# A change to a kernel

A Trainium2 kernel in raw Bass. Each change is traced through the code before it is run; then its result is given, and at the end why.

## The inputs

From the reference program:

~~~python
D_MODEL = 2048
BATCH = 1
SEQ = 256
DEPTH = 1
CTX_LEN = 256
GRID_W = 64
ATTN_HEADS = 8
ATTN_HEAD_DIM = 64
ATTN_VALUE_DIM = 2 * ATTN_HEAD_DIM
ATTN_WIDTH = ATTN_HEADS * ATTN_VALUE_DIM
QK_WIDTH = 2 * ATTN_HEADS * ATTN_HEAD_DIM
ROPE_THETA = 10000.0
Q_BLOCK = 128
POOL_WINDOWS = (2, 4, 8, 16)
POOL_GROUPS = len(POOL_WINDOWS)
POOL_WIDTH = D_MODEL // 2
POOL_GROUP_DIM = POOL_WIDTH // POOL_GROUPS
N_BRANCHES = 2
D_FF = 4 * D_MODEL
EPS = 1e-6
Q_OFF = 0
K_OFF = Q_OFF + QK_WIDTH
V_OFF = K_OFF + QK_WIDTH
P_OFF = V_OFF + ATTN_WIDTH
G_OFF = P_OFF + POOL_WIDTH
IN_WIDTH = G_OFF + N_BRANCHES * D_MODEL
DEPTH_2 = 2
N_MIXERS = 3
HEAD_DIM = 64
ROPE_DIM = HEAD_DIM // 4
ROPE_THETA_2 = 500000.0
NORM_EPS = 1e-5
A_HEADS = D_MODEL // HEAD_DIM
A_KV_HEADS = A_HEADS // 8
A_GROUP = A_HEADS // A_KV_HEADS
A_WIDTH = A_HEADS * HEAD_DIM
A_KV_WIDTH = A_KV_HEADS * HEAD_DIM
A_IN = 2 * A_WIDTH + 2 * A_KV_WIDTH
A_WINDOW = 128
A_QBLOCK = 128
B_HEADS = D_MODEL // HEAD_DIM
def setup_inputs(seed=0):
    out = dict(first_inputs(seed))
    for name, value in second_inputs(seed + 1).items():
        if name != "x":
            out[name + "_2"] = value
    return out
def setup_inputs(seed=0):
    import zlib
    import numpy as np
    out = dict(_drawn_inputs(seed))
    spreads = {}
    factors = {'q_norm_w': 4.414,
     'k_norm_w': 3.638,
     'lambda_q1': 8.0,
     'lambda_q2': 3.935,
     'norm_w_2': 8.0,
     'final_norm_w_2': 2.784,
     'a_sinks_2': 8.0,
     'b_cmp_k_pos_2': 8.0,
     'b_cmp_k_w1_2': 3.632,
     'b_cmp_k_w2_2': 3.637,
     'b_cmp_v_pos_2': 6.603}
    for name, (base, spread) in spreads.items():
        noise = np.random.default_rng([zlib.crc32(name.encode()), seed]).standard_normal(out[name].shape)
        drawn = base * np.exp(spread * noise) if base else spread * noise
        out[name] = __import__('jax').numpy.asarray(drawn.astype(out[name].dtype))
    for name, factor in factors.items():
        out[name] = (out[name] * factor).astype(out[name].dtype)
    return out
~~~

## The kernel

This version passes the check below. Parts that the changes do not touch are left out, as marked.

~~~python
from contextlib import ExitStack
import concourse.bass as bass
import concourse.mybir as mybir
import numpy as np
F32, F32R, I32 = mybir.dt.float32, mybir.dt.float32r, mybir.dt.int32
ACT = mybir.ActivationFunctionType
ALU = mybir.AluOpType
AX = mybir.AxisListType
P = 128
D = 2048
KT = D // P
NW = 512
UK = 4
L = 256
T = L // P
HEADS1, VD = 8, 128
W1 = 1024
EPS1, EPS2 = 1e-6, 1e-5
LAM_INIT = 0.8 - 0.6
HD = 64
KVG = 4
# ... lines 22 to 29 left out
UNIT, GROUP = {}, {}
UNITS = _g = 0
for _name, _nu, _ng in PHASES:
    UNIT[_name], GROUP[_name] = UNITS, _g
# ... lines 34 to 41 left out
RMS = {"rows": 0, "att1": 4, "mlp": 28, "a": 29, "b": 30, "final": 31}
# ... lines 43 to 54 left out
    before = sum(tiles[:n]) // 2
# ... lines 56 to 58 left out
def dit_kernel(nc, a, out):
    ctx = ExitStack()
    sb = lambda n, s, d=F32: ctx.enter_context(nc.sbuf_tensor(n, s, d))
    sem = lambda n: ctx.enter_context(nc.semaphore(n))
# ... lines 63 to 76 left out
    res3, rows3 = v3(res, D), v3(rows, D)
# ... lines 78 to 85 left out
    silu_c = sb("silu_c", [P, 2, KT])
    mean, rstd, neghalf = sb("mean", [P, 12]), sb("rstd", [P, 12]), sb("neghalf", [P, 12])
# ... lines 88 to 102 left out
    junk = big[:, 4096:6144]
# ... lines 104 to 126 left out
    hid = v3(rows[:, 0:2048], W1)
    q2, z2 = v3(big[:, 0:4096], D), v3(big[:, 4096:8192], D)
# ... lines 129 to 135 left out
    kTw = z2[0:HD, 0, 0:1024]
    kdup = z2[:, 0, 1024:2048].rearrange("p (t g n) -> p t g n", t=T, g=KVG)
    kcT = z2[:, 1, 0:1024]
    cmpv = z2[0:NC, 1, 0:256]
    cmpk_g, cmpv_g = cols1[0:HD, 0:NC], modcol[0:NC, :]
    v_g = z2[:, 1, 256:512].rearrange("p (w t n) -> p w t n", w=2, t=T)
    blkT = z2[:, 1, 1024:1984].rearrange("p (l g c) -> p l g c", l=16, g=KVG)
    w1c = v3(rows, 256)
    w2c = qkv[:, 8192:8448].rearrange("p (w k n) -> p w k n", w=2, k=2)
    hx, hy, hz = sm[0:60, 0, :], sm[0:60, 1, :], sm[0:60, 2, :]
    hT = v3(qkv[:, 6144 + 768:6144 + 888], 60)
    rope_t = [qkv[:, 8448 + 128 * n:8448 + 128 * (n + 1)] for n in range(4)]
    causal, windowed = tab[:, 0:384], tab[:, 384:640]
# ... lines 149 to 154 stand in the diff
    sm_b = [sm_a[0], [sm3[h // 4][:, h % 4, :] for h in range(HG)]]
    otmp = z2[:, 1, 512:1024]
    fin_w = big[:, 0:2048]
    acc = ctx.enter_context(nc.psum_tensor("acc", [P, 4, NW], F32))
    turn = ctx.enter_context(nc.psum_tensor("turn", [P, 2, NW], F32))
# ... lines 160 to 162 left out
    raw_in = [sem(f"raw_in{i}") for i in range(4)]
    hi_ready, lo_ready = sem("hi_ready"), sem("lo_ready")
    units_used = sem("units_used")
    acc_freed = sem("acc_freed")
    turned = sem("turned")
    hi_rounded, xt_ready = sem("hi_rounded"), sem("xt_ready")
    act_chain, dve_chain = sem("act_chain"), sem("dve_chain")
# ... lines 170 to 176 stand in the diff
    pe_passed, act_passed, dve_passed, pool_passed = (sem(n) for n in ("pe_passed", "act_passed", "dve_passed", "pool_passed"))
    lam_sum, half_set = sem("lam_sum"), sem("half_set")
    pool_in, pooled, pooled_copied = sem("pool_in"), sem("pooled"), sem("pooled_copied")
    slab_ready, slab_turned, slabT_ready = sem("slab_ready"), sem("slab_turned"), sem("slabT_ready")
# ... lines 181 to 187 stand in the diff
    probs_turned, out2, out2_taken = (sem(n) for n in ("probs_turned", "out2", "out2_taken"))
    probsT_ready = sem("probsT_act"), sem("probsT_dve")
    cmp_w_in, dup_ready, cmp_turned, cmp_copied, blk_ready, hid_ready = (sem(n) for n in (
        "cmp_w_in", "dup_ready", "cmp_turned", "cmp_copied", "blk_ready", "hid_ready"))
    gelu_x, gelu_arg, gelu_tanh, gelu_done, hT_turned, hT_ready, cmp_out, cmp_stored = (sem(n) for n in (
        "gelu_x", "gelu_arg", "gelu_tanh", "gelu_done", "hT_turned", "hT_ready", "cmp_out", "cmp_stored"))
    gate_ready, values_ready, gated, fin_in, out_sent = sem("gate_ready"), sem("values_ready"), sem("gated"), sem("fin_in"), sem("out_sent")
# ... lines 195 to 197 left out
    def chained(eng, signal):
        count = [0, 0]
        def link(ins, i=None):
            count[0] += 1
            ins.then_inc(signal, 1)
            eng.wait_ge(signal, plus(count[0], count[1], i))
        def looped(per, turns):
            count[1] = per
            start = count[0]
            def end():
                assert count[0] - start == per, (count[0] - start, per)
                count[0], count[1] = start + per * turns, 0
# ... lines 210 to 213 left out
    def _(sp):
        def load(u, src, i=None, per=0):
            if not (u < 4 and i is None):
                sp.wait_ge(lo_ready, plus(2 * (u - 3), 2 * per, i))
            sp.dma_start(raw[:, u % 4], src.rearrange("(k p) n -> p k n", p=P)).then_inc(raw_in[u % 4], 16)
# ... lines 219 to 224 left out
        with sp.Fori(1, 8) as j:
            for k in range(4):
                sp.wait_ge(lo_ready, 8 * j + 2 * (k - 3))
# ... lines 228 to 235 left out
        for half, c0 in ((0, 2 * D), (1, 5 * D)):
            with sp.Fori(0, 2) as j:
                for k in range(4):
                    up = (a["w_a_up"], a["w_b_up"])[k // 2]
                    u = UNIT["up"] + 24 * half + 3 * k
                    load(u, up[(k % 2) * 512:(k % 2 + 1) * 512, bass.ds(half * W1 + j * NW, NW)], j, 12)
                    for n in range(2):
                        m = 2 * k + n
                        load(u + 1 + n, a["w_mod"][(m % 4) * 512:(m % 4 + 1) * 512,
                                                   bass.ds(c0 + j * W1 + (m // 4) * NW, NW)], j, 12)
        column_blocks("wo", a["w_o"], 0, 4)
        with sp.Fori(0, 8) as e:
            for n in range(2):
                for k in range(4):
                    load(UNIT["mlp"] + 4 * n + k,
                         a["w_ff1"][k * 512:(k + 1) * 512, bass.ds(e * W1 + n * NW, NW)], e, 16)
            for n in range(4):
                for k in range(2):
                    load(UNIT["mlp"] + 8 + 2 * n + k,
                         a["w_ff2"][bass.ds(e * W1 + k * 512, 512), n * NW:(n + 1) * NW], e, 16)
        column_blocks("a_in", a["a_w_in"], 0, 5)
        column_blocks("a_z", a["a_w_in"], 0, 4, c0=D + 2 * KVG * HD)
        column_blocks("a_out", a["a_w_out"], 0, 4)
        column_blocks("b_att", a["b_w_in"], 0, 4, c0=D)
# ... lines 260 to 268 stand in the diff
        pool.dma_start(rows3, a["ctx"].rearrange("(t p) n -> p t n", p=P)).then_inc(rows_in, 16)
        pool.dma_start(res3, a["x"].rearrange("(t p) n -> p t n", p=P)).then_inc(rows_in, 16)
        small = [
            (sel[:, :], a["c_sel"]),
            (vec2[V_NORM1:V_NORM2, :], a["norm_attn_w"].rearrange("(r n) -> r n", n=P)),
# ... lines 274 to 285 left out
        for dst, src in small:
            slow = {"allow_slow_non_contiguous": True} if dst.dtype == I32 else {}
            pool.dma_start(dst, src, **slow).then_inc(params_in, 16)
        pool.wait_ge(half_set, 1)
        def root(n, width, i=None, per=0):
            pool.wait_ge(mean_ready, plus(n + 1, per, i))
            pool.tensor_tensor(rstd[:, 0:width], mean[:, 0:width], neghalf[:, 0:width], ALU.pow).then_inc(rstd_ready, 1)
# ... lines 293 to 305 left out
        pool.dma_start(ga_b, a["b_mod"][2 * D:3 * D].partition_broadcast(P)).then_inc(bias_in, 16)
        pool.dma_start(gm_b, a["b_mod"][5 * D:6 * D].partition_broadcast(P)).then_inc(bias_in, 16)
        pool.dma_start(tab[:, 0:672], a["c_masks"]).then_inc(masks_in, 16)
        pool.wait_ge(acc_freed, GROUP["wo"])
        pool.dma_start(res3, a["x"].rearrange("(t p) n -> p t n", p=P)).then_inc(x_in, 16)
        root(RMS["mlp"], 2)
        root(RMS["a"], 2)
        def queries(n, g):
            apart(pool, q_turned, 1 + plus(4 * n, 4, g), pool_passed)
            pool.tensor_copy(qs, q2[:, :, bass.ds(g * NW, NW)]).then_inc(qs_ready, 1)
        pool.wait_ge(roped, 1)
        with pool.Fori(0, KVG) as g:
            queries(0, g)
            apart(pool, out2, 2 + plus(4 * ROUND_A, 8, g), pool_passed)
            pool.tensor_copy(v_g[:, 0], kv_a[:, :, bass.ds(256 + g * HD, HD)]).then_inc(values_ready, 1)
# ... lines 321 to 340 left out
        pool.dma_start(fin_w, a["final_norm_w"].partition_broadcast(P)).then_inc(fin_in, 16)
        root(RMS["final"], 2)
    @block.scalar
    def _(act):
        for signal in (head_sq, exp1):
            act.sem_inc(signal, 1)
        link, looped = chained(act, act_chain)
        def split_halves(first, n, i=None, per=0):
            for k, half in ((h // 2, h % 2) for h in range(first, first + n)):
                if k < UNITS:
                    if half == 0:
                        act.wait_ge(raw_in[k % 4], plus(16 * (k // 4 + 1), 4 * per, i))
                    if k >= 2:
                        act.wait_ge(units_used, plus(2 * k - 3 + half, 2 * per, i))
                    on = slice(half * UK // 2, (half + 1) * UK // 2)
                    act.activation(whi[:, k % 2, on], raw[:, k % 4, on], ACT.Copy).then_inc(hi_ready, 1)
        def split(u, n, i=None, per=0):
            split_halves(2 * u, 2 * n, i, per)
# ... lines 359 to 361 left out
        def group_done(last, i=None, per=0):
            act.wait_ge(units_used, plus(2 * last + 2, 2 * per, i))
        def banks(g):
            return acc[:, 2 * (g % 2):2 * (g % 2) + 2, :]
        def build(g, k, dst, scale=None, shift=None, i=None, per=0):
# ... lines 367 to 369 left out
            if scale is None:
                act.activation(out2, bank, ACT.Copy).then_inc(hi_rounded, 1)
# ... lines 372 to 375 left out
            else:
# ... lines 377 to 382 left out
                act.activation(out2, mtmp[:, g % 2, :], ACT.Copy).then_inc(hi_rounded, 1)
# ... lines 384 to 388 left out
        act.activation(cols1[:, :], aux[:, 0, 0:P], ACT.Copy).then_inc(cols_ready, 1)
        act.wait_ge(cols_ready, 1)
        act.activation(silu_c[:, :, :].rearrange("p c k -> p (c k)"), cols1[:, 96:128], ACT.Silu).then_inc(silu_exp, 1)
        split(0, 2)
        u0 = UNIT["mod1"]
        act.wait_ge(rows_in, 32)
        with act.Fori(0, 4) as i:
            act.activation(junk, arena[:, bass.ds(i * D, D)], ACT.Square, accum_out=lam[:, 6:7]).then_inc(sumsq_ready, 1)
            for n in range(2):
# ... lines 398 to 401 left out
                act.activation(modrow1[0:4, n, :], acc[0:4, 2 * n, :], ACT.Copy).then_inc(acc_freed, 1)
        act.wait_ge(setup_turned, 2)
        act.activation(cols2[:, :], aux[:, 0, 0:V_END], ACT.Copy).then_inc(cols_ready, 1)
# ... lines 405 to 412 left out
        u0 = UNIT["ctx"]
        with act.Fori(0, 2) as i:
            for n in range(2):
                split(u0 + 4 * n + 2, 4, i, 8)
                group_done(u0 + 4 * n + 3, i, 8)
                act.activation(kv_out[:, i, 2:4, n * NW:(n + 1) * NW], banks(n), ACT.Copy).then_inc(acc_freed, 1)
        for g in range(8):
            build(BUILD["x"] + g, 2 * g, xhi, lambda k: scale_x[:, k:k + 1], lambda k: shift_x[:, k:k + 1])
        u0 = UNIT["in"]
        dst = [qk6[:, 0:2, :], qk6[:, 2:4, :], v1[:, 0:2, :], u_rows]
        for g in range(8):
# ... lines 424 to 427 left out
            act.activation(dst[g // 2][:, :, (g % 2) * NW:(g % 2 + 1) * NW], banks(g), ACT.Copy).then_inc(acc_freed, 1)
# ... lines 429 to 432 left out
        u0, g0 = UNIT["att"], GROUP["att"]
        with act.Fori(0, HEADS1) as h:
            act.wait_ge(slab_turned, 1 + (h + 1))
            act.activation(slabT, aux_flat[:, 0:768], ACT.Copy).then_inc(slabT_ready, 1)
# ... lines 437 to 442 left out
            def copy_probs(t):
                act.wait_ge(attn_turned, plus(t + 1, T, h))
                act.activation(probT, aux[:, 0, :], ACT.Copy).then_inc(attnT_ready, 1)
            def copy_output(t):
                act.wait_ge(head_out, plus(t + 1, T, h))
                act.activation(orow[:, t, :], aux[:, 1, 0:VD], ACT.Copy).then_inc(head_sq, 1)
# ... lines 449 to 457 left out
            group_done(u0 + 6, h, 8)
            act.activation(gates[:, :, bass.ds(h * NW, NW)], banks(0), ACT.Tanh, scale=0.5).then_inc(acc_freed, 1)
            act.wait_ge(modcol_ready, 1 + plus(4, 1, h))
            group_done(u0 + 7, h, 8)
            act.activation(modrow2[0:4, :], acc[0:4, 2, :], ACT.Copy).then_inc(modrow_ready, 1)
# ... lines 463 to 468 left out
        u0 = UNIT["up"]
        with act.Fori(0, 4) as i:
            split(u0 + 2, 6, i, 12)
            for n in range(2):
                if n == 0:
                    act.wait_ge(modcol_ready, 1 + plus(12, 1, i))
                group_done(u0 + 5 + 6 * n, i, 12)
                act.activation(modrow3[0:4, n, :], turn[0:4, n, :], ACT.Copy).then_inc(modrow_ready, 1)
# ... lines 477 to 484 stand in the diff
            def relu(n):
                group_done(u0 + 4 * n + 3, e, 16)
                act.activation(hid[:, :, n * NW:(n + 1) * NW], banks(n), ACT.Relu).then_inc(acc_freed, 1)
            def hidden(g):
                build(b0 + g, 2 * g, hhi, i=e, per=4)
# ... lines 490 to 505 left out
        def mean_squares():
            for t in range(T):
                act.activation(rows3[:, t], res3[:, t], ACT.Square, accum_out=lam[:, 6 + t:7 + t]).then_inc(sumsq_ready, 1)
# ... lines 509 to 517 left out
        u0 = UNIT["a_in"]
        for g in range(4):
# ... lines 520 to 528 left out
            if g == 0:
                act.wait_ge(norm_ready, 1)
            scaled(q2[:, :, g * NW:(g + 1) * NW], banks(g), ACT.Copy, norm_q).then_inc(acc_freed, 1)
        split_halves(2 * (u0 + 18), 8)
        group_done(u0 + 16 + 3)
        scaled(kv_a, banks(0), ACT.Copy, norm).then_inc(acc_freed, 1)
        def turn_keys(n, dst):
            act.wait_ge(kT_turned, n + 1)
            act.activation(dst, turn_flat[0:HD, :], ACT.Copy).then_inc(kT_ready, 1)
# ... lines 538 to 553 left out
        def copy_probs(r, g, per, p, keys):
# ... lines 555 to 557 left out
            act.activation(pT[0:n, p % 2, 0:w], turn[0:n, p % 2, 0:w], ACT.Copy).then_inc(probsT_ready[0], 1)
# ... lines 559 to 567 left out
        def gate(u0, g):
            apart(act, units_used, plus(2 * u0 + 8, 8, g), act_passed)
            scaled(q2[:, :, bass.ds(g * NW, NW)], banks(1), ACT.Tanh, norm_half).then_inc(gate_ready, 1)
# ... lines 571 to 582 left out
        u0, g0 = UNIT["b_att"], GROUP["b_att"]
        for n in range(4):
# ... lines 585 to 593 left out
            if n == 0:
                act.wait_ge(norm_ready, 2)
            if n < 3:
                scaled(kv6[:, :, n * NW:(n + 1) * NW], banks(g0 + n), ACT.Copy, norm).then_inc(acc_freed, 1)
            else:
                scaled(gate_b, banks(g0 + 3)[:, :, 0:B_GATES], ACT.Sigmoid, norm).then_inc(acc_freed, 1)
        def step(kind, n):
            if kind == "turn":
                act.wait_ge(cmp_turned, n + 1)
                act.activation(kcT, turn_flat, ACT.Copy).then_inc(cmp_copied, 1)
            elif kind == "hidden":
                act.wait_ge(hid_ready, n + 1)
                act.activation(hx, aux[0:60, 0, 0:256], ACT.Copy).then_inc(gelu_x, 1)
                act.wait_ge(gelu_arg, n + 1)
                act.activation(hy, hy, ACT.Tanh, scale=0.7978845608028654).then_inc(gelu_tanh, 1)
            elif kind == "turn_hidden":
                act.wait_ge(hT_turned, n + 1)
                act.activation(hT, v3(aux[:, 1, 0:120], 60), ACT.Copy).then_inc(hT_ready, 1)
            elif kind == "out":
                act.wait_ge(cmp_out, n + 1)
                if n == 0:
                    act.activation(cmpk[:, :], aux[0:HD, 0, 0:60], ACT.Copy).then_inc(cmp_stored, 1)
                else:
                    act.activation(cmpv, aux[0:NC, 0, 0:256], ACT.Copy).then_inc(cmp_stored, 1)
            else:
                turn_keys(n, (kTs, kTw)[n - 1])
        for u in range(16):
# ... lines 621 to 623 left out
            if u % 4 == 3:
                group_done(u0 + 16 + u)
                scaled(q2[:, :, u // 4 * NW:(u // 4 + 1) * NW], banks(g0 + u // 4), ACT.Copy, norm_q).then_inc(acc_freed, 1)
        with act.Fori(0, KVG) as g:
            queries(4, g, "b_z")
            rounds(ROUND_B, KEYS_B, g, sm_b, "b_z")
# ... lines 630 to 638 stand in the diff
            dve.sem_inc(signal, n)
        link, looped = chained(dve, dve_chain)
        bc = lambda ap, shape: ap.to_broadcast(shape)
        def split_halves(first, n, i=None, per=0):
            for k, half in ((h // 2, h % 2) for h in range(first, first + n)):
                if k < UNITS:
                    on = slice(half * UK // 2, (half + 1) * UK // 2)
                    dve.wait_ge(hi_ready, plus(2 * k + 1 + half, 2 * per, i))
                    dve.tensor_tensor(wlo[:, k % 2, on], raw[:, k % 4, on], whi[:, k % 2, on].bitcast(F32), ALU.subtract)\
                       .then_inc(lo_ready, 1)
        def split(u, n, i=None, per=0):
            split_halves(2 * u, 2 * n, i, per)
# ... lines 651 to 653 left out
        def group_done(last, i=None, per=0):
            dve.wait_ge(units_used, plus(2 * last + 2, 2 * per, i))
        def banks(g):
            return acc[:, 2 * (g % 2):2 * (g % 2) + 2, :]
        def build(g, k, hi, lo, scale=None, shift=False, i=None, per=0):
# ... lines 659 to 663 left out
            elif scale is None:
                dve.tensor_tensor(flat(lo), bank, flat(hi).bitcast(F32), ALU.subtract).then_inc(xt_ready, 1)
            else:
                for n in range(2):
                    ins = dve.scalar_tensor_tensor(lo[:, k + n, :], bank[:, n * L:(n + 1) * L], scale(k + n),
                                                   hi[:, k + n, :].bitcast(F32), ALU.mult, ALU.subtract)
                ins.then_inc(xt_ready, 1)
        def left_operand_of_conditions():
            sc = silu_c[:, :, :].rearrange("p c k -> p k c")
# ... lines 673 to 688 stand in the diff
        u0 = UNIT["mod1"]
        with dve.Fori(0, 4) as i:
            end = looped(0, 4)
            split(u0 + 2, 4, i, 8)
            dve.wait_ge(sumsq_ready, i + 1)
            dve.tensor_scalar(mean[:, 0:1], lam[:, 6:7], 1.0 / D, EPS1, ALU.mult, ALU.add).then_inc(mean_ready, 1)
            split(u0 + 6, 2, i, 8)
            dve.wait_ge(rstd_ready, i + 1)
            part = arena[:, bass.ds(i * D, D)]
            dve.tensor_scalar(part, part, rstd[:, 0:1], None, ALU.mult).then_inc(normed, 1)
            split(u0 + 8, 2, i, 8)
            dve.wait_ge(modcol_ready, 1 + (i + 1))
            dve.tensor_copy(modcol[:, bass.ds(i * 16, 16)], aux[:, 1, 0:16]).then_inc(modcol_taken, 1)
# ... lines 702 to 705 left out
        for c, (sc, sh) in enumerate(((scale_x, shift_x), (scale_ctx, shift_ctx))):
            link(dve.tensor_tensor(sc[:, :], mc[:, c, 16:32], cols1[:, 16:32], ALU.add))
            ins = dve.scalar_tensor_tensor(sc[:, :], sc[:, :], 1.0, cols2[:, V_NORM1:V_NORM1 + KT], ALU.add, ALU.mult)
            link(ins)
            ins = dve.tensor_tensor(sh[:, :], mc[:, c, 0:16], cols1[:, 0:16], ALU.add)
# ... lines 711 to 733 left out
        for part in (6.28125, 0.0019350051879882812, 3.0199159819567e-07):
# ... lines 735 to 738 left out
        dve.tensor_scalar(angk, angk, -1.0, float(np.float32(np.pi / 2)), ALU.mult, ALU.add).then_inc(sin_arg, 1)
# ... lines 740 to 750 left out
        def prepare(h, i, root):
            src = qk6[:, :, bass.ds(h * P, P)]
            link(dve.tensor_tensor(slab2, src, src, ALU.mult), i)
            link(dve.tensor_reduce(mean[:, 0:12], slab2.rearrange("p s (c d) -> p (s c) d", c=2), AX.X, ALU.add), i)
            dve.tensor_scalar(mean[:, 0:12], mean[:, 0:12], 1.0 / HD, EPS1, ALU.mult, ALU.add).then_inc(mean_ready, 1)
            dve.wait_ge(rstd_ready, root)
# ... lines 757 to 765 left out
            dve.tensor_tensor(slab, slab, slab2, ALU.add).then_inc(slab_ready, 1)
        prepare(0, None, RMS["att1"] + 1)
        u0 = UNIT["att"]
        def head(h, i, last=False):
# ... lines 770 to 778 left out
            def output(t):
# ... lines 780 to 783 left out
                dve.tensor_scalar(mean[:, 0:1], mean[:, 0:1], 1.0 / VD, EPS1, ALU.mult, ALU.add).then_inc(mean_ready, 1)
                dve.wait_ge(rstd_ready, plus(root, 3, h))
# ... lines 786 to 803 left out
            dve.tensor_copy(modcol[:, bass.ds(h * 8, 8)], acc[:, 3, 0:8]).then_inc(modcol_taken, 1)
# ... lines 805 to 816 left out
        dve.tensor_tensor(shift_x[:, :], mc[:, 0, 0:16], cols1[:, 48:64], ALU.add).then_inc(cond_ready, 1)
        dve.wait_ge(bias_in, 32)
        for half, gate in enumerate((ga_b, gm_b)):
            u0 = UNIT["up"] + 24 * half
            with dve.Fori(0, 2) as i:
                end = looped(1, 2)
                split(u0 + 2, 10, i, 12)
                group_done(u0 + 9, i, 12)
                cols = bass.ds(half * W1 + i * NW, NW)
                for n, (dst, g) in enumerate(((upa, cols), (upb, bass.ds(D + half * W1 + i * NW, NW)))):
                    for t in range(T):
                        ins = dve.scalar_tensor_tensor(dst[:, t, :], gates[:, t, g], 1.0, acc[:, 2 * n + t, :], ALU.add, ALU.mult)
                    ins.then_inc(acc_freed, 1) if n == 0 else link(ins, i)
                dve.tensor_tensor(rows3[:, :, cols], upa, upb, ALU.add).then_inc(acc_freed, 1)
                split(u0 + 12, 2, i, 12)
                dve.wait_ge(modcol_ready, 1 + plus(13 + 2 * half, 1, i))
                part = gate[:, bass.ds(i * W1, W1)]
                dve.tensor_tensor(part, aux_flat, part, ALU.add).then_inc(modcol_taken, 1)
# ... lines 835 to 837 left out
        dve.wait_ge(x_in, 16)
        u0, g0 = UNIT["wo"], GROUP["wo"]
        with dve.Fori(0, 2) as i:
            end = looped(2, 2)
            for n in range(2):
                split(u0 + 4 * n + 2, 4, i, 8)
                group_done(u0 + 4 * n + 3, i, 8)
                cols = bass.ds(i * W1 + n * NW, NW)
# ... lines 846 to 853 stand in the diff
        link(dve.memset(yacc, 0.0))
        norm_a = lambda k: cols2[:, V_NORM_A + k:V_NORM_A + k + 1]
        norm_b = lambda k: cols2[:, V_NORM_B + k:V_NORM_B + k + 1]
        def quarter(e, u0, g0, b0, s0, last=False):
            def square(n):
                dve.wait_ge(acc_freed, plus(g0 + n + 1, 6, e))
                part = hid[:, :, n * NW:(n + 1) * NW]
                dve.tensor_tensor(part, part, part, ALU.mult).then_inc(squared, 1)
# ... lines 862 to 873 left out
            for n in range(4):
# ... lines 875 to 879 left out
                group_done(u0 + 9 + 2 * n, e, 16)
                cols = slice(n * NW, (n + 1) * NW)
                part = yacc[:, :, cols]
                dve.tensor_tensor(part, banks(n), part, ALU.add).then_inc(acc_freed, 1)
                if last:
                    dve.wait_ge(acc_freed, g0 + 2 + n + 1)
# ... lines 886 to 892 stand in the diff
            dve.tensor_scalar(norm_q[:, :], rstd[:, 0:T], HD ** -0.5, None, ALU.mult)
            dve.tensor_scalar(norm_half[:, :], rstd[:, 0:T], 0.5, None, ALU.mult).then_inc(norm_ready, 1)
        with dve.Fori(0, 7) as e:
            quarter(e, UNIT["mlp"], GROUP["mlp"], BUILD["hidden"], 0)
        quarter(None, UNIT["mlp"] + 7 * 16, GROUP["mlp"] + 7 * 6, BUILD["hidden"] + 7 * 4, 14, last=True)
# ... lines 898 to 900 left out
        norms(1, RMS["a"])
        split(UNIT["a_in"] + 3, 3)
        def rotate(x, n_heads, i=None):
            x1, x2 = x[:, :, :, 0:ROT], x[:, :, :, ROT:2 * ROT]
            shape = [P, T, n_heads, ROT]
            cos, sin = (bc(w[:, :, :].unsqueeze(2), shape) for w in (ropc, rops))
            tmp = [r[:, 0:T * n_heads * ROT].rearrange("p (t h d) -> p t h d", t=T, d=ROT) for r in rope_t]
            for dst, src, w in ((tmp[0], x1, cos), (tmp[1], x2, sin), (tmp[2], x2, cos), (tmp[3], x1, sin)):
                ins = dve.tensor_tensor(dst, src, w, ALU.mult)
            link(ins, i)
            dve.tensor_tensor(x1, tmp[0], tmp[1], ALU.subtract)
            ins = dve.tensor_tensor(x2, tmp[2], tmp[3], ALU.add)
            return ins
        heads_of = lambda x, n: x.rearrange("p t (h d) -> p t h d", h=n)
        with dve.Fori(0, 4) as i:
            end = looped(2, 4)
            dve.wait_ge(acc_freed, GROUP["a_in"] + 1 + i)
# ... lines 918 to 920 left out
        dve.wait_ge(acc_freed, GROUP["a_z"])
        rotate(heads_of(kv_a[:, :, 0:256], KVG), KVG).then_inc(roped, 1)
        def maxima(r, g, per, sm, keys, mask, pairs):
            for p in pairs:
                apart(dve, scores2, plus(4 * r + p + 1, 4 * per, g), dve_passed)
                for h in (2 * p, 2 * p + 1):
                    ins = dve.tensor_tensor_reduce(out=sm[r % 2][h][:, 0:keys], in0=acc[:, p % 2, (h % 2) * L:(h % 2) * L + keys],
                                                   in1=mask, scale=1.0, scalar=3 * NEG, op0=ALU.add, op1=ALU.max,
                                                   accum_out=m8[:, r % 2, h:h + 1])
                ins.then_inc(masked2, 1)
        def less_maxima(r, g, per, sink, any_key):
# ... lines 932 to 938 left out
            if sink:
                dve.wait_ge(max2, plus(r + 1, per, g))
                dve.tensor_tensor(sk[:, r % 2, :], top, sinks[:, bass.ds(g * HG, HG)], ALU.add).then_inc(sink_arg, 1)
# ... lines 942 to 946 left out
        def outputs(r, g, per, t, sink, any_key, gate):
# ... lines 948 to 959 left out
            dst = rows3[:, t, bass.ds(g * NW, NW)]
            w = bc(total.unsqueeze(2), [P, HG, HD])
            if not gate:
                dve.tensor_tensor(dst.rearrange("p (h d) -> p h d", h=HG), o, w, ALU.mult).then_inc(out2_taken, 1)
# ... lines 964 to 967 left out
        def rounds(r0, kinds, g, sm, name, sink=False):
# ... lines 969 to 987 left out
            cols = bass.ds(g * NW, NW)
            dve.wait_ge(gate_ready, plus(GATES_BEFORE[name] + 1, 1, g))
            dve.scalar_tensor_tensor(q2[:, :, cols], q2[:, :, cols], 1.0, banks(1), ALU.add, ALU.mult).then_inc(acc_freed, 1)
            dve.wait_ge(acc_freed, plus(GROUP[name] + 1, 1, g))
            dve.wait_ge(out2_taken, 2 + plus(r0 + per, per, g))
            for t in range(T):
                ins = dve.scalar_tensor_tensor(rows3[:, t, cols], rows3[:, t, cols], norm[:, t:t + 1], q2[:, t, cols],
# ... lines 995 to 997 left out
        with dve.Fori(0, KVG) as g:
            end = looped(6, KVG)
            rounds(ROUND_A, [(P, causal[:, 0:P], 0, None, None), (L, windowed, 1, None, None)], g, sm_a, "a_z",
                   sink=True)
# ... lines 1002 to 1015 stand in the diff
                for g in (u // 4 * 2 - 2, u // 4 * 2 - 1):
                    build(BUILD["b"] + g, 2 * g, xhi, xlo, norm_b)
            if u % 4 == 3:
                n = u // 4
                group_done(UNIT["a_out"] + u)
                part = res3[:, :, n * NW:(n + 1) * NW]
                dve.tensor_tensor(part, banks(GROUP["a_out"] + n), part, ALU.add).then_inc(acc_freed, 1)
# ... lines 1023 to 1025 left out
        norms(2, RMS["b"])
        split(UNIT["b_att"] + 3, 3)
        with dve.Fori(0, 3) as i:
            split(UNIT["b_att"] + 6, 4, i, 4)
        def twice(n):
            src = kv6[:, :, n * 256:(n + 1) * 256].rearrange("p t (g d) -> p t g d", g=KVG)
            dve.tensor_copy(kdup[:, :, :, 0:HD], src)
            dve.tensor_copy(kdup[:, :, :, HD:P], src).then_inc(dup_ready, 1)
        def step(kind, n):
            if kind == "turn":
                dve.wait_ge(cmp_copied, n + 1)
                pos = cols2[:, V_KPOS + 16 * n:V_KPOS + 16 * n + 16]
                for half in range(2):
# ... lines 1039 to 1054 left out
        dve.wait_ge(acc_freed, GROUP["b_att"] + 3)
# ... lines 1056 to 1059 left out
        for u in range(16):
# ... lines 1061 to 1063 left out
            if u % 4 == 3:
                dve.wait_ge(acc_freed, GROUP["b_att"] + 5 + u // 4)
                ins = rotate(heads_of(q2[:, :, u // 4 * NW:(u // 4 + 1) * NW], HG), HG)
                link(ins) if u < 15 else ins.then_inc(roped, 1)
        with dve.Fori(0, KVG) as g:
            end = looped(20, KVG)
            kinds = []
            for t in range(T):
                mask = causal[:, 0:P] if t == 0 else causal[:, P:3 * P]
                kinds += [(NC, cmp_mask[:, NC * t:NC * t + NC], t, cmp_any[:, t:t + 1], 0),
                          ((t + 1) * P, mask, t, None, 1), ((t + 1) * P, mask, t, None, 2)]
            rounds(ROUND_B, kinds, g, sm_b, "b_z")
# ... lines 1076 to 1092 stand in the diff
            pe.sem_inc(signal, n)
        def multiply(u, k, k_units, bank0, k_first=0, hi=xhi, lo=xlo, i=None, per=0, width=NW, tiles=range(UK)):
            for kk in tiles:
                if kk % 2 == 0:
                    pe.wait_ge(lo_ready, plus(2 * u + 1 + kk // 2, 2 * per, i))
                kt = k_first + UK * k + kk
                w_hi, w_lo = whi[:, u % 2, kk, 0:width], wlo[:, u % 2, kk, 0:width]
                for t in range(T):
                    bank = acc[:, bank0 + t, 0:width]
                    tok = slice(t * P, (t + 1) * P)
# ... lines 1103 to 1108 left out
        def product(u0, g, k_units, k_first=0, hi=xhi, lo=xlo, built=None, i=None, per=0, g_count=0, g_per=0, width=NW):
# ... lines 1110 to 1132 left out
        def turn_rows(name, src, pairs=range(8), i=None, per=0, ready=None):
            for g in pairs:
                n = (BUILD[name] if name in BUILD else name) + g
                if ready is not None:
                    ready(g)
                if n >= 2:
                    pe.wait_ge(xt_ready, plus(n - 1, per, i))
                for k in range(2):
                    for t in range(T):
                        mm = pe.transpose(turn[:, n % 2, k * L + t * P:k * L + (t + 1) * P],
                                          src[:, t, (2 * g + k) * P:(2 * g + k + 1) * P], ident[:, :])
                mm.then_inc(turned, 1)
        def built(name, i=None, per=0):
            return lambda k: pe.wait_ge(xt_ready, plus(BUILD[name] + 2 * k + 2, per, i))
        def groups(name, turns, first=0, build=None, i_width=2):
# ... lines 1148 to 1163 left out
        pe.wait_ge(normed, 4)
# ... lines 1165 to 1169 left out
        pe.wait_ge(acc_freed, GROUP["att"])
# ... lines 1171 to 1180 left out
        u0, g0 = UNIT["att"], GROUP["att"]
        with pe.Fori(0, HEADS1) as h:
            def fill(k):
                if k == 0:
                    pe.wait_ge(acc_freed, plus(g0, 1, h))
# ... lines 1186 to 1239 left out
        pe.wait_ge(acc_freed, GROUP["up"])
        u0, g0 = UNIT["up"], GROUP["up"]
        with pe.Fori(0, 4) as i:
            for k in range(4):
                if k % 2 == 0:
                    pe.wait_ge(acc_freed, plus(g0 + k // 2 - 1, 2, i))
# ... lines 1246 to 1252 left out
            pe.wait_ge(modcol_taken, 1 + plus(12, 1, i))
            for n in range(2):
                mm = pe.matmul(aux[:, n, :], sel[0:4, 0:P], modrow3[0:4, n, :], start=True, stop=True)
            mm.then_inc(modcol_ready, 1)
        pe.wait_ge(acc_freed, GROUP["wo"])
# ... lines 1258 to 1265 stand in the diff
                turn_rows(b0, hid, pairs, i=e, per=4,
                          ready=lambda g: pe.wait_ge(squared, plus(s0 + g // 2 + 1, 2, e)))
            product(u0, 0, 4, built=built("mlp"), i=e, per=16, g_count=g0, g_per=6)
            pe.wait_ge(acc_freed, plus(g0, 6, e))
# ... lines 1270 to 1273 left out
            pe.wait_ge(acc_freed, plus(g0 + 1, 6, e))
# ... lines 1275 to 1281 left out
            for n in range(1, 4):
                pe.wait_ge(acc_freed, plus(g0 + 1 + n, 6, e))
                for k in range(2):
                    multiply(u0 + 8 + 2 * n + k, k, 2, 2 * (n % 2), 0, hhi, hlo, e, 16)
                    if last and k == 0:
                        turn_rows("a", res3, (2 * n - 2, 2 * n - 1), ready=lambda g: pe.wait_ge(res_done, g // 2 + 1))
# ... lines 1288 to 1290 left out
        u0, g0 = UNIT["a_in"], GROUP["a_in"]
        for g in range(2):
            pe.wait_ge(acc_freed, g0 + g - 1)
            for k in range(4):
# ... lines 1295 to 1297 left out
                if g == 0 and k == 0:
                    turn_rows("a", res3, (6, 7), ready=lambda g: pe.wait_ge(res_done, 4))
# ... lines 1300 to 1375 left out
        def filler(name, g):
            done = [0]
            def fill(part, n):
                for _ in range(FILLS[name][part][n]):
                    k, kk = divmod(done[0], UK)
                    done[0] += 1
                    if k == 0 and kk == 0:
                        pe.wait_ge(acc_freed, plus(GROUP[name], 1, g))
# ... lines 1384 to 1397 left out
        u0, g0 = UNIT["a_out"], GROUP["a_out"]
        through = lambda g: pe.wait_ge(acc_freed, g0 + g // 2 + 1)
        for n in range(4):
            pe.wait_ge(acc_freed, g0 + n - 1)
# ... lines 1402 to 1407 left out
        u0, g1 = UNIT["b_att"], GROUP["b_att"]
# ... lines 1409 to 1416 left out
        g0 = g1
# ... lines 1418 to 1452 left out
        for u in range(16):
            if u % 4 == 0:
                pe.wait_ge(acc_freed, g0 + 4 + u // 4 - 1)
# ... lines 1456 to 1471 left out
        groups("b_out", 2, build="b_o")
    ctx.close()
def shape_constants():
# ... lines 1475 to 1486 left out
    half = HD // 2
# ... lines 1488 to 1537 left out
~~~

## The check

Each version is built for the chip and then run in the instruction-level simulator with its race detector on. The run must end, and the outputs must be finite and agree with the reference within bounds. A version can fail by a data race, a semaphore race, a deadlock, NaN or inf, wrong values, a read of memory that it has not written, or a refusal by the build. The simulator fills memory that was never written with NaN and refuses most reads of bytes that still belong to an earlier tile. The race detector takes semaphore waits and drains, with what follows from them, as order. Queue order serves between TensorE's matmuls and transposes, except in the row-tile case below; on another engine it does not order a compute instruction's write after an earlier compute instruction's read, whatever the distance. It also counts as data races, when nothing orders them, two engines on one PSUM bank and 32-partition quadrant, reads included; two matmuls from different row tiles of one tiling mode into one bank and quadrant; and two Pool instructions in which different Q7 cores both read or both write the same 16 partitions, the cores being counted from each operand's start partition. A wait on an engine's compute instruction covers its earlier compute instructions. Most reads of SBUF or PSUM bytes last written under another tensor's name are refused, padding included.

## Change 1, to the kernel above

~~~diff
--- before.py
+++ after.py
@@ -149,6 +149,7 @@
     cmp_mask, cmp_any = tab[:, 640:670], tab[:, 670:672]
     sk = silu_c[:, :, 0:8]
     norm, norm_q, norm_half = (silu_c[:, 0, 8 + T * n:8 + T * n + T] for n in range(3))
+    sq_part = silu_c[:, 1, 8:16].rearrange("p (t n) -> p t n", t=T)
     sm2 = v3(qkv[:, 1024:3072], L)
     sm_a = [[x[:, h, :] for h in range(HG)] for x in (sm, sm2)]
     sm3 = v3(z2[:, 0, 1024:2048], L), v3(z2[:, 1, 1024:2048], L)
@@ -170,7 +171,7 @@
     params_in, setup_turned, cols_ready = sem("params_in"), sem("setup_turned"), sem("cols_ready")
     silu_exp, modw_ready = sem("silu_exp"), sem("modw_ready")
     sumsq_ready, mean_ready, rstd_ready = sem("sumsq_ready"), sem("mean_ready"), sem("rstd_ready")
-    normed = sem("normed")
+    normed, normed_act = sem("normed"), sem("normed_act")
     modcol_ready, modcol_taken = sem("modcol_ready"), sem("modcol_taken")
     modrow_ready, bias_in, c_in, rows_in = sem("modrow_ready"), sem("bias_in"), sem("c_in"), sem("rows_in")
     cond_ready, lam_done, sin_arg, sin_done = sem("cond_ready"), sem("lam_done"), sem("sin_arg"), sem("sin_done")
@@ -181,7 +182,8 @@
     scores1, max1, exp1, attn1 = sem("scores1"), sem("max1"), sem("exp1"), sem("attn1")
     attn_turned, attnT_ready, head_out, head_done = sem("attn_turned"), sem("attnT_ready"), sem("head_out"), sem("head_done")
     head_sq = sem("head_sq")
-    x_in, squared, res_done, norm_ready, norm_done = (sem(n) for n in ("x_in", "squared", "res_done", "norm_ready", "norm_done"))
+    x_in, squared, res_done, norm_ready = (sem(n) for n in ("x_in", "squared", "res_done", "norm_ready"))
+    weighted, final_act, final_dve = sem("weighted"), sem("final_act"), sem("final_dve")
     masks_in, roped, kT_turned, kT_ready = sem("masks_in"), sem("roped"), sem("kT_turned"), sem("kT_ready")
     qs_ready, q_turned, qT_ready = sem("qs_ready"), sem("q_turned"), sem("qT_ready")
     scores2, masked2, max2, exp2, sink_arg, sink_exp = (sem(n) for n in ("scores2", "masked2", "max2", "exp2", "sink_arg", "sink_exp"))
@@ -260,9 +262,12 @@
         column_blocks("b_att", a["b_w_in"], 16, 4)
         column_blocks("b_z", a["b_w_in"], 0, 4, c0=D + 6 * KVG * HD + B_GATES)
         column_blocks("b_out", a["b_w_out"], 0, 4)
-        sp.wait_ge(norm_done, 1)
-        sp.dma_start(out.rearrange("(t p) n -> p t n", p=P), rows3).then_inc(out_sent, 16)
-        sp.wait_ge(out_sent, 16)
+        for half in range(2):
+            for t, through in enumerate((final_act, final_dve)):
+                cols = slice(half * W1, (half + 1) * W1)
+                sp.wait_ge(through, half + 1)
+                sp.dma_start(out[t * P:(t + 1) * P, cols], rows3[:, t, cols]).then_inc(out_sent, 16)
+        sp.wait_ge(out_sent, 64)
     @block.gpsimd
     def _(pool):
         pool.memset(neghalf[:, :], -0.5).then_inc(half_set, 1)
@@ -477,8 +482,19 @@
                 split(u0 + 8 + 4 * n, 4 - 2 * n, i, 12)
         for g in range(8):
             build(BUILD["mix"] + g, 2 * g, xhi, lambda k: 0.5)
-        with act.Fori(0, 4) as i:
-            split(UNIT["wo"] + 2, 4, i, 4)
+        def squares(n, group, junk):
+            act.wait_ge(acc_freed, group + 1)
+            cols = slice(n * NW, (n + 1) * NW)
+            for t in range(T):
+                act.activation(junk[:, t, cols], res3[:, t, cols], ACT.Square, accum_out=sq_part[:, t, n:n + 1])\
+                   .then_inc(sumsq_ready, 1)
+        for n in range(4):
+            split(UNIT["wo"] + 4 * n + 2, 4)
+            squares(n, GROUP["wo"] + n, rows3)
+        act.wait_ge(rstd_ready, RMS["mlp"] + 1)
+        for n in range(4):
+            cols = slice(n * NW, (n + 1) * NW)
+            act.activation(rows3[:, 0, cols], res3[:, 0, cols], ACT.Copy, scale=rstd[:, 0:1]).then_inc(normed_act, 1)
         for g in range(8):
             build(BUILD["mlp"] + g, 2 * g, xhi, lambda k: scale_x[:, k:k + 1], lambda k: shift_x[:, k:k + 1])
         def quarter(e, u0, b0, last=False):
@@ -630,9 +646,14 @@
             gate(UNIT["b_z"], g)
         for g in range(8):
             build(BUILD["b_o"] + g, 2 * g, xhi, lambda k: 0.5)
-        with act.Fori(0, 3) as i:
-            split(UNIT["b_out"] + 2, 4, i, 4)
-        split(UNIT["b_out"] + 14, 2)
+        for n in range(4):
+            split(UNIT["b_out"] + 4 * n + 2, 4)
+            squares(n, GROUP["b_out"] + n, z2)
+        act.wait_ge(rstd_ready, RMS["final"] + 1)
+        act.wait_ge(weighted, 1)
+        for half in range(2):
+            part = rows3[:, 0, half * W1:(half + 1) * W1]
+            act.activation(part, part, ACT.Copy, scale=rstd[:, 0:1]).then_inc(final_act, 1)
     @block.vector
     def _(dve):
         for signal, n in ((modcol_taken, 1), (masked2, 4), (out2_taken, 2)):
@@ -673,16 +694,10 @@
             dve.memset(cflat[:, 4 * KT:].bitcast(F32), 0.0)
             link(dve.tensor_copy(cvec[:, :, 0:2], sc))
             dve.tensor_tensor(cvec[:, :, 2:4], sc, cvec[:, :, 0:2].bitcast(F32), ALU.subtract).then_inc(modw_ready, 1)
-        def rms_rows(n, eps, dst, src, width):
-            for t in range(T):
-                ins = dve.tensor_tensor_reduce(out=dst[:, t], in0=src[:, t], in1=src[:, t], scale=1.0, scalar=0.0,
-                                               op0=ALU.mult, op1=ALU.add, accum_out=mean[:, t:t + 1])
-            link(ins)
-            dve.tensor_scalar(mean[:, 0:T], mean[:, 0:T], 1.0 / width, eps, ALU.mult, ALU.add).then_inc(mean_ready, 1)
-            dve.wait_ge(rstd_ready, n + 1)
-            for t in range(T):
-                ins = dve.tensor_scalar(dst[:, t], src[:, t], rstd[:, t:t + 1], None, ALU.mult)
-            return ins
+        def mean_of_blocks(sums, eps):
+            dve.wait_ge(sumsq_ready, sums)
+            link(dve.tensor_reduce(mean[:, 0:T], sq_part, AX.X, ALU.add))
+            dve.tensor_scalar(mean[:, 0:T], mean[:, 0:T], 1.0 / D, eps, ALU.mult, ALU.add).then_inc(mean_ready, 1)
         dve.wait_ge(silu_exp, 1)
         left_operand_of_conditions()
         split(0, 2)
@@ -846,8 +861,11 @@
                 link(dve.tensor_tensor(mtmp, banks(n), bc(ga_b[:, cols].unsqueeze(1), [P, T, NW]), ALU.mult), i)
                 dve.tensor_tensor(res3[:, :, cols], res3[:, :, cols], mtmp, ALU.add).then_inc(acc_freed, 1)
             end()
-        dve.wait_ge(acc_freed, GROUP["mlp"])
-        rms_rows(RMS["mlp"], EPS1, rows3, res3, D).then_inc(normed, 1)
+        mean_of_blocks(4 + 4 * T, EPS1)
+        dve.wait_ge(rstd_ready, RMS["mlp"] + 1)
+        for n in range(4):
+            cols = slice(n * NW, (n + 1) * NW)
+            dve.tensor_scalar(rows3[:, 1, cols], res3[:, 1, cols], rstd[:, 1:2], None, ALU.mult).then_inc(normed, 1)
         for g in range(8):
             build(BUILD["mlp"] + g, 2 * g, xhi, xlo, shift=True)
         dve.wait_ge(xt_ready, BUILD["hidden"])
@@ -886,7 +904,7 @@
                     link(dve.tensor_tensor(part, part, bc(gm_b[:, cols].unsqueeze(1), [P, T, NW]), ALU.mult))
                     dve.tensor_tensor(res3[:, :, cols], res3[:, :, cols], part, ALU.add).then_inc(res_done, 1)
         def norms(n, root):
-            dve.wait_ge(sumsq_ready, 4 + T * n)
+            dve.wait_ge(sumsq_ready, 4 + 4 * T + T * n)
             dve.tensor_scalar(mean[:, 0:T], lam[:, 6:8], 1.0 / D, EPS2, ALU.mult, ALU.add).then_inc(mean_ready, 1)
             dve.wait_ge(rstd_ready, root + 1)
             dve.tensor_copy(norm[:, :], rstd[:, 0:T])
@@ -1002,14 +1020,6 @@
             end()
         for g in range(8):
             build(BUILD["a_o"] + g, 2 * g, ghi, glo, lambda k: 0.5)
-        def residual(name, turns):
-            u0, g0 = UNIT[name], GROUP[name]
-            with dve.Fori(0, turns) as i:
-                for n in range(2):
-                    split(u0 + 4 * n + 2, 4, i, 8)
-                    group_done(u0 + 4 * n + 3, i, 8)
-                    part = res3[:, :, bass.ds(i * W1 + n * NW, NW)]
-                    dve.tensor_tensor(part, banks(g0 + n), part, ALU.add).then_inc(acc_freed, 1)
         for u in range(16):
             split(UNIT["a_out"] + u + 2, 1)
             if u >= 4 and u % 4 == 1:
@@ -1076,17 +1086,21 @@
             end()
         for g in range(8):
             build(BUILD["b_o"] + g, 2 * g, xhi, xlo, lambda k: 0.5)
-        residual("b_out", 1)
-        u0, g0 = UNIT["b_out"], GROUP["b_out"]
-        for n in (2, 3):
-            split(u0 + 4 * n + 2, 4)
-            group_done(u0 + 4 * n + 3)
-            part = res3[:, :, n * NW:(n + 1) * NW]
-            dve.tensor_tensor(part, banks(g0 + n), part, ALU.add).then_inc(acc_freed, 1)
-        dve.wait_ge(acc_freed, g0 + 4)
-        link(rms_rows(RMS["final"], EPS2, rows3, res3, D))
         dve.wait_ge(fin_in, 16)
-        dve.tensor_tensor(rows3, rows3, bc(fin_w.unsqueeze(1), [P, T, D]), ALU.mult).then_inc(norm_done, 1)
+        for n in range(4):
+            split(UNIT["b_out"] + 4 * n + 2, 4)
+            group_done(UNIT["b_out"] + 4 * n + 3)
+            cols = slice(n * NW, (n + 1) * NW)
+            dve.tensor_tensor(res3[:, :, cols], banks(GROUP["b_out"] + n), res3[:, :, cols], ALU.add).then_inc(acc_freed, 1)
+            dve.wait_ge(acc_freed, GROUP["b_out"] + n + 1)
+            ins = dve.tensor_tensor(rows3[:, :, cols], res3[:, :, cols], bc(fin_w[:, cols].unsqueeze(1), [P, T, NW]), ALU.mult)
+        ins.then_inc(weighted, 1)
+        mean_of_blocks(4 + 12 * T, EPS2)
+        dve.wait_ge(weighted, 1)
+        dve.wait_ge(rstd_ready, RMS["final"] + 1)
+        for half in range(2):
+            part = rows3[:, 1, half * W1:(half + 1) * W1]
+            dve.tensor_scalar(part, part, rstd[:, 1:2], None, ALU.mult).then_inc(final_dve, 1)
     @block.tensor
     def _(pe):
         for signal, n in ((modcol_ready, 1), (slab_turned, 1), (out2, 2), (q_turned, 1)):
@@ -1258,8 +1272,10 @@
         turn_rows("mix", rows3)
         groups("wo", 2, build="mix")
         pe.wait_ge(cond_ready, 2)
-        pe.wait_ge(normed, 5)
-        turn_rows("mlp", rows3)
+        def normed_rows(g):
+            pe.wait_ge(normed_act, g // 2 + 1)
+            pe.wait_ge(normed, 4 + g // 2 + 1)
+        turn_rows("mlp", rows3, ready=normed_rows)
         u0, g0 = UNIT["mlp"], GROUP["mlp"]
         def quarter(e, u0, g0, b0, s0, last=False):
             def hidden(pairs):
~~~

### Trace

1. The hunks in order.
   - `sq_part`: new view `silu_c[:, 1, 8:16]`, shape [P, 2, 4].
   - Semaphores: `normed_act`, `weighted`, `final_act` and `final_dve` are added; `norm_done` goes.
   - SP: one output DMA becomes four (two column halves, two row tiles), and the final wait is 64.
   - ACT, `wo`: the `Fori` of splits is unrolled. `squares` is added (junk into `rows3`, sums into `sq_part`, increments `sumsq_ready`), then scaled copies of tile 0 into `rows3`.
   - ACT, `b_out`: unrolled, `squares` with junk in `z2`, then in-place scaling of `rows3` tile 0.
   - DVE: `rms_rows` becomes `mean_of_blocks`. The mlp part scales tile 1 in four column blocks. `norms` waits 4*T higher. `residual` goes. The `b_out` tail multiplies by `fin_w` first and scales by rstd last.
   - PE: `turn_rows("mlp")` takes per-block waits.

2. Does `sq_part` share bytes with a live view? `silu_c` is [P, 2, 16]. `sk` takes columns 0:8 of both rows; `norm`, `norm_q` and `norm_half` take row 0, columns 8:14. Row 1, columns 8:16 held Silu results that `left_operand_of_conditions` used at the start. The ACT write in `wo` follows `act.wait_ge(acc_freed, group + 1)`, raised by a much later DVE instruction. The overlap question closes there. All eight slots are written (t = 0, 1; n = 0 to 3) before the reduce.

3. ACT junk into `rows3` during `wo`: may PE still be transposing `rows3` for "mix"? For n = 0 the wait needs `GROUP["wo"] + 1`. DVE gives that increment after `group_done(u0 + 4 * n + 3, i, 8)`, thus after PE used unit 3. That group contracts over all 16 k tiles, so all the "mix" transposes precede it on PE, and a wait on a PE instruction covers its earlier ones. The incrementing instruction is itself the write of `res3[:, :, cols]`, so the Square reads finished data.

4. Can the unrolled ACT stream stall on itself? At n = 0 it splits units 2 to 5, then waits for group 0, which needs units 0 to 3. At n = 1 it splits 6 to 9 and group 1 needs 4 to 7; at n = 3 it splits 14 to 17 and needs 12 to 15. Every group's units are split before the wait for it, and DVE keeps the same two-unit lead. No cycle here.

5. mlp normalisation. `mean_of_blocks(4 + 4 * T, EPS1)` waits for 12. The setup loop gives 4 (`sumsq_ready` once per i in `act.Fori(0, 4)`, matched by DVE's `i + 1`). `squares` gives 4 × 2 = 8. Total 12: met. The reduce is linked before the `tensor_scalar` reads `mean`. The latter raises `mean_ready` for `root(RMS["mlp"], 2)`, one increment as before.

6. The scaled copies. ACT writes tile 0 over its own junk, DVE writes tile 1 over ACT's junk. Both wait for `rstd_ready` at `RMS["mlp"] + 1`, which follows `mean_ready`, which follows all eight Squares. The removed `dve.wait_ge(acc_freed, GROUP["mlp"])` is replaced by that chain, since the last Square waited for the fourth `wo` increment. `normed` goes 4 to 8; PE needs 5, 5, 6, 6, 7, 7, 8, 8 and `normed_act` 1, 1 to 4, 4. Transpose pair g covers 256 columns, so `g // 2` is the right 512-column block.

7. `norms`. `mean_squares` adds T = 2 per call. `norms(1, RMS["a"])` waits for 4 + 8 + 2 = 14, and 12 + 2 = 14. `norms(2, RMS["b"])` waits for 4 + 8 + 4 = 16, and 14 + 2 = 16. The shift by 4*T matches the added Squares.

8. The final wait: does `mean_of_blocks(4 + 12 * T, EPS2)` match? It asks for 4 + 24 = 28. The count stands at 16 after `norms(2)`. In `b_out`, `squares(n, GROUP["b_out"] + n, z2)` runs for n = 0 to 3 with two increments each: 8. The count ends at 24, which is 4 + 10 * T, four short.

9. Could some other instruction supply the four? The printed increments are the setup Square, `mean_squares` and `squares`. The call lines of `mean_squares` are left out, but the passing `norms` waits of 4 + T and 4 + 2T fit one call each for "a" and "b". An extra call before either would let that wait be met early. After `norms(2)`, the old final norm computed its sums on DVE in `rms_rows` and needed no Square from ACT. The printed ACT tail after `b_o` has only the four `squares` calls. Nothing printed reaches 28.

10. Consequence. DVE stops at `dve.wait_ge(sumsq_ready, sums)` with 24, so the last `mean_ready` is never raised. Pool's `root(RMS["final"], 2)` waits for 32 on `mean_ready`. ACT, past its Squares, waits for `rstd_ready` at `RMS["final"] + 1` = 32. SP waits for `final_act` at 1. All four wait for ever.

11. Anything earlier in the tail? The `rows3` product by `fin_w` comes after `group_done` of a `b_out` group, so the "b_o" transposes of `rows3` are done. Its read of `res3` follows a wait on its own `acc_freed` increment. ACT's junk in `z2` (`big[:, 4096:8192]`) is disjoint from `fin_w` (`big[:, 0:2048]`), and its attention readers precede `b_out` through the same `acc_freed` wait.

12. `dve.wait_ge(fin_in, 16)` now stands before the `b_out` splits. The Pool lines just before the `fin_w` load are left out, so what Pool waits for there cannot be read; a cycle there would also be a hang. The four output DMAs sum to 64, and each waits for the producer of its half.

13. Weighing: the `wo` and mlp changes close by counts 12, 14 and 16 and by `acc_freed`. The one certain fault on every schedule is the final `sumsq_ready` wait for 28 against 24 increments. No race or illegal operand is seen to come before it. The forecast is a hang close to the end of the kernel.

Verdict before the run: it deadlocks (chance of passing: 4 in 100).

### Result

The version deadlocked.

~~~text
DeadlockException: Deadlock detected!
simulate(): machine quiescent with 8 timeline(s) still parked — deadlock:
  The program has branches, so an instruction said to be still to come may never run.
  Core 0: DVE is stuck at I-5843 (TensorReduce, kernel.py:699): sumsq_ready (Sem118) is 24 and must be >= 28. Everything found on this core that adds to it has run; ACT I-3315 (Activation, kernel.py:489) is the last in program order.
  Core 0: PL is stuck at I-1120 (TensorTensor, kernel.py:297): mean_ready (Sem119) is 31 and must be >= 32. DVE I-5845 (TensorScalarPtr, kernel.py:700) would add 1, but comes 1 instruction after I-5843, where DVE is stuck.
  Core 0: PE is stuck at I-11829 (EventSemaphore): barrier_Pool_Activation_PE_DVE_SP_release (Sem97) is 0 and must be >= 1. PL I-11836 (EventSemaphore) would add 4, but comes 4 instructions after I-1120, where PL is stuck.
  Core 0: ACT is stuck at I-3317 (EventSemaphore, just before kernel.py:656): rstd_ready (Sem120) is 31 and must be >= 32. PL I-1120 (TensorTensor, kernel.py:297) would add 1, but PL is stuck at it.
  Core 0: SP is stuck at I-926 (DMACopy, kernel.py:269): final_act (Sem159) is 0 and must be >= 1. ACT I-3318 (Activation, kernel.py:656) would add 1, but comes 1 instruction after I-3317, where ACT is stuck; 1 more instruction would add to it.
~~~

## Trying a fix

Steps 8 to 10 found this: DVE parks in the `tensor_reduce` of `mean_of_blocks(4 + 12 * T, EPS2)`, with `sumsq_ready` at 24 against 28. ACT gives only 4 + 10 * T. The repair is that count; extra increments would signal no sums.

~~~diff
--- before.py
+++ after.py
@@ -1096,5 +1096,5 @@
             ins = dve.tensor_tensor(rows3[:, :, cols], res3[:, :, cols], bc(fin_w[:, cols].unsqueeze(1), [P, T, NW]), ALU.mult)
         ins.then_inc(weighted, 1)
-        mean_of_blocks(4 + 12 * T, EPS2)
+        mean_of_blocks(4 + 10 * T, EPS2)
         dve.wait_ge(weighted, 1)
         dve.wait_ge(rstd_ready, RMS["final"] + 1)
~~~

The wait becomes 24, reached with the last of the eight `b_out` Squares, so all of `sq_part` is written before the reduce. DVE then raises `mean_ready` to 32, Pool raises `rstd_ready` to 32, and ACT, DVE and SP can finish. The risk is the tail that never ran: the in-place scaling of `rows3` and four output DMAs. Their waits on `weighted`, `final_act` and `final_dve` appear complete, and 4 × 16 gives 64, so a pass is likely. Chance of passing: 93 in 100.

The patched version passed the check.

The run confirms the count: with a wait for 24 the program ends, and the final scaling and the output DMAs, which had never run, pass too. The patched version was not run on a chip. The patch cures the fault and gives up nothing of the change, neither an overlap nor a part of it. The other printed `sumsq_ready` waits already match, so no second place needs mending. No run tested a single hunk alone.

## Why change 1 failed

A `wait_ge` passes only when the increments given so far sum to at least its number, and increments that no instruction gives are missing on every schedule. Before the change the last norm had no such wait, since `rms_rows` computed its sums on DVE; moving them to ACT made the constant matter.

A chip would hang as well (not run): the Trainium skill's page on debugging hangs names unsatisfiable semaphore waits as a usual cause of a kernel hang.

The trace in hindsight. Steps 8 and 10 decided it, and both hold.

Step 9 rested on left-out call lines of `mean_squares`; the counter value and the note that everything found to add to it has run fit one call for each of the two norms. Step 12 left open whether the earlier `fin_in` wait could hang; DVE got past it to I-5843, so it did not. The patched version, which differs only in the constant, passed, which settles the doubts about order in steps 2 to 7 and 11 for the simulator only.

To carry over. When a change adds increments to a counting semaphore or adds a wait on it, recount every wait on it, the last one included. For each wait, add up the amounts given up to and including the last increment that it must cover, and compare that sum with the constant. A constant above all that can be given before the wait passes is a hang; one that is too low can let the wait pass early.
